# A change to a kernel

A Trainium2 kernel in raw Bass. Each change is traced through the code before it is run; then its result is given, and at the end why.

## The inputs

From the reference program:

~~~python
D_MODEL = 1024
BATCH = 1
SEQ = 256
DEPTH = 2
HEAD_DIM = 64
GROUP_HEADS = 4
GROUP_WIDTH = GROUP_HEADS * HEAD_DIM
N_GROUPS = 4
MIX_WIDTH = N_GROUPS * GROUP_WIDTH
ROPE_THETA = 10000.0
EPS = 1e-6
Q_BLOCK = 128
NEG = -1e30
MLA_Q_RANK = 192
MLA_KV_RANK = 128
MLA_NOPE = 64
MLA_ROPE = 32
MLA_V = 64
MLA_QK = MLA_NOPE + MLA_ROPE
SWA_KV_HEADS = 2
WINDOW = 128
MOBA_BLOCK = 256
MOBA_TOPK = 3
D_FF = 2816
CONV_WIDTH = 3
PLE_DIM = 256
SB_COLS = 3 * GROUP_WIDTH
MLA_COLS = MLA_Q_RANK + MLA_KV_RANK + MLA_ROPE
SWA_COLS = GROUP_WIDTH + 2 * SWA_KV_HEADS * HEAD_DIM
MOBA_COLS = 3 * GROUP_WIDTH
OFF_SB = 0
OFF_MLA = OFF_SB + SB_COLS
OFF_SWA = OFF_MLA + MLA_COLS
OFF_MOBA = OFF_SWA + SWA_COLS
N_IN = OFF_MOBA + MOBA_COLS
kernel_name = 'hybrid_parallel_head_groups_block'
_drawn_inputs = setup_inputs
def setup_inputs(seed: int = 0) -> dict:
    key = jax.random.key(seed)
    ks = jax.random.split(key, 32)
    f32 = jnp.float32
    def nrm(k, shape, fan_in):
        return jax.random.normal(k, shape, f32) * (fan_in ** -0.5)
    def gain(k, shape):
        return 1.0 + 0.05 * jax.random.normal(k, shape, f32)
    L = DEPTH
    return {
        'x': jax.random.normal(ks[0], (BATCH, SEQ, D_MODEL), f32),
        'p': jax.random.normal(ks[1], (DEPTH, BATCH, SEQ, PLE_DIM), f32),
        'positions': jnp.tile(jnp.arange(SEQ, dtype=jnp.int32)[None, :], (BATCH, 1)),
        'attn_norm': gain(ks[2], (L, D_MODEL)),
        'w_in': nrm(ks[3], (L, D_MODEL, N_IN), D_MODEL),
        'mla_q_norm': gain(ks[4], (L, MLA_Q_RANK)),
        'mla_w_uq': nrm(ks[5], (L, MLA_Q_RANK, GROUP_HEADS * MLA_QK), MLA_Q_RANK),
        'mla_kv_norm': gain(ks[6], (L, MLA_KV_RANK)),
        'mla_w_ukv': nrm(ks[7], (L, MLA_KV_RANK, GROUP_HEADS * (MLA_NOPE + MLA_V)), MLA_KV_RANK),
        'mla_q_gain': gain(ks[8], (L, MLA_QK)),
        'mla_k_gain': gain(ks[9], (L, MLA_QK)),
        'swa_q_gain': gain(ks[10], (L, HEAD_DIM)),
        'swa_k_gain': gain(ks[11], (L, HEAD_DIM)),
        'swa_sinks': 0.5 * jax.random.normal(ks[12], (L, GROUP_HEADS), f32),
        'moba_q_gain': gain(ks[13], (L, HEAD_DIM)),
        'moba_k_gain': gain(ks[14], (L, HEAD_DIM)),
        'group_norm': gain(ks[15], (L, MIX_WIDTH)),
        'w_o': nrm(ks[16], (L, MIX_WIDTH, D_MODEL), MIX_WIDTH * 2 * DEPTH),
        'ffn_norm': gain(ks[17], (L, D_MODEL)),
        'w_up': nrm(ks[18], (L, D_MODEL, 2 * D_FF), D_MODEL),
        'conv_w': nrm(ks[19], (L, CONV_WIDTH, 2 * D_FF), CONV_WIDTH),
        'conv_b': 0.01 * jax.random.normal(ks[20], (L, 2 * D_FF), f32),
        'w_down': nrm(ks[21], (L, D_FF, D_MODEL), D_FF * 2 * DEPTH),
        'ple_proj': nrm(ks[22], (L, PLE_DIM, D_MODEL), PLE_DIM * 2 * DEPTH),
        'ple_gate': nrm(ks[23], (L, D_MODEL, D_MODEL), D_MODEL),
    }
def setup_inputs(seed=0):
    import zlib
    import numpy as np
    out = dict(_drawn_inputs(seed))
    spreads = {}
    factors = {'mla_q_norm': 4.667,
     'mla_q_gain': 4.278,
     'mla_k_gain': 4.526,
     'swa_q_gain': 4.066,
     'swa_k_gain': 4.485,
     'swa_sinks': 64.0,
     'moba_q_gain': 4.8,
     'moba_k_gain': 4.567,
     'conv_b': 8.0}
    for name, (base, spread) in spreads.items():
        noise = np.random.default_rng([zlib.crc32(name.encode()), seed]).standard_normal(out[name].shape)
        drawn = base * np.exp(spread * noise) if base else spread * noise
        out[name] = __import__('jax').numpy.asarray(drawn.astype(out[name].dtype))
    for name, factor in factors.items():
        out[name] = (out[name] * factor).astype(out[name].dtype)
    return out
~~~

## The kernel

This version passes the check below. Parts that the changes do not touch are left out, as marked.

~~~python
from contextlib import ExitStack
import numpy as np
import concourse.bass as bass
from concourse import mybir
F32 = mybir.dt.float32
F32R = mybir.dt.float32r
BF16 = mybir.dt.bfloat16
I32 = mybir.dt.int32
ALU = mybir.AluOpType
ACT = mybir.ActivationFunctionType
AX = mybir.AxisListType
P = 128
D = 1024
SEQ = 256
DEPTH = 2
TT = SEQ // P
# ... lines 17 to 96 left out
PER_LAYER = {
# ... lines 98 to 106 left out
    "wo_done": 3, "x_mid": 4, "tap2": 4 * STEPS, "tap1": 4 * STEPS, "conv_done": 4 * STEPS,
    "low_half": 2 * STEPS, "up_summed": 2 * STEPS,
    "silu": STEPS, "prod": STEPS, "g_high": STEPS, "g_low": STEPS,
# ... lines 110 to 127 left out
def build(nc, x_in, p_cols, positions, w_in, w_uq, w_ukv, attn_cols, norm_gains,
          small_gains, w_o, w_up, conv_cols, w_down, ple_proj, ple_gate, out):
    with ExitStack() as ctx:
# ... lines 131 to 142 left out
        hT = sb("hT", [P, KT, SEQ])
        hT_hl = sb("hT_hl", [P, KT, 2, SEQ], F32R)
        hT_h, hT_l = hT_hl[:, :, 0], hT_hl[:, :, 1]
        gT_h = sb("gT_h", [P, 2, 2, SEQ], F32R)
        gT_l = sb("gT_l", [P, 2, 2, SEQ], F32R)
        with nc.sbuf_tensor("pT_l", [P, 2, SEQ], F32R) as pT_l:
            pass
        pT = sb("pT", [P, 2, SEQ])
        pT_h = sb("pT_h", [P, 2, SEQ], F32R)
        ng = sb("ng", [P, 2 * D])
        gcol = sb("gcol", [P, DEPTH, KT])
        rrow = sb("rrow", [P, SEQ])
        sg = sb("sg", [P, S_ALL])
        with nc.sbuf_tensor("uq_l", [P, 2, H * QK], F32R) as uq_l:
            pass
        uq = sb("uq", [P, 2, H * QK])
        uq_h = sb("uq_h", [P, 2, H * QK], F32R)
        with nc.sbuf_tensor("ukv_l", [P, H * 2 * HD], F32R) as ukv_l:
            pass
        ukv = sb("ukv", [P, H * 2 * HD])
        ukv_h = sb("ukv_h", [P, H * 2 * HD], F32R)
        conv = sb("conv", [P, 4, 2 * FT])
        ident = sb("ident", [P, P])
        ident_b = sb("ident_b", [P, P], BF16)
        causal = sb("causal", [P, P], BF16)
        above = sb("above", [P, P], BF16)
        neg_tri = sb("neg_tri", [P, P])
        neg_ones = sb("neg_ones", [P, P])
        neg_tri_r = sb("neg_tri_r", [P, P], F32R)
        neg_ones_r = sb("neg_ones_r", [P, P], F32R)
        inv_freq = sb("inv_freq", [P, HD // 2])
        pos_i = sb("pos_i", [P, TT], I32)
        pos_f = sb("pos_f", [P, TT])
        rope_c = sb("rope_c", [P, TT, HD])
        rope_s = sb("rope_s", [P, TT, HD])
        rope_c32 = sb("rope_c32", [P, TT, PE_DIM])
        rope_s32 = sb("rope_s32", [P, TT, PE_DIM])
        gc = sb("gc", [P, 4, TT, HD])
        gs = sb("gs", [P, 4, TT, HD])
        pr = sb("pr", [P, 2, TT, 512])
        rot = sb("rot", [P, TT, 512])
        lat = sb("lat", [P, 1280])
        kpe = sb("kpe", [P, TT, PE_DIM])
        tmp = sb("tmp", [P, 1024])
        mT = sb("mT", [P, 2, H, SEQ])
        qk_moba = sb("qk_moba", [P, H + 2, SEQ])
        qk_swa = sb("qk_swa", [P, H + 1, SEQ])
        qk_sb = sb("qk_sb", [P, H + 2, SEQ])
        v_moba = sb("v_moba", [P, TT, GW])
        v_swa = sb("v_swa", [P, TT, 2 * HD])
        v_sb = sb("v_sb", [P, TT, GW])
        with nc.sbuf_tensor("pb_r", [P, 1536], F32R) as pb_r:
            pass
        pb = sb("pb", [P, 1536])
        with nc.sbuf_tensor("pt_r", [P, 1536], F32R) as pt_r:
            pass
        pt = sb("pt", [P, 1536])
        st = sb("st", [P, ST_ALL])
        neg_half = sb("neg_half", [P, 16])
        ps = ctx.enter_context(nc.psum_tensor("ps", [P, 8, 512], F32))
        mk = hT[:].rearrange("p k n -> p (k n)")[:, 0:TT * H * QK].rearrange(
            "p (t h n) -> p t h n", t=TT, h=H)
        up_l = hT[:, 0:4, :]
        mq = lat[:, 0:768].rearrange("p (t h n) -> p t h n", t=TT, h=H)
        mkv = pr[:, 0].rearrange("p t (h n) -> p t h n", h=H)
        pp = [pr[:, t, half] for t in range(TT) for half in range(2)]
        sb_e, sb_sp = pb, pt
        cT_h, cT_l = (a[:, 0:768].rearrange("p (k n) -> p k n", k=3) for a in (pb_r, pt_r))
        sp_h = [gT_h[:, 0].rearrange("p k n -> p (k n)"), gT_h[:, 1].rearrange("p k n -> p (k n)"),
                gT_l[:, 0].rearrange("p k n -> p (k n)")]
        def mixed(high, g):
            return (gT_h if high else gT_l)[:, 0] if g == GROUP_ORDER[0] else (
                hT_h if high else hT_l)[:, 2 * g:2 * g + 2, :]
# ... lines 216 to 221 stand in the diff
        ffn_l_made = sem("ffn_l_made")
        w_used = sem("w_used")
        x_landed = [sem(f"x_landed{t}") for t in range(TT)]
        pos_landed = sem("pos_landed")
        gcol_landed = sem("gcol_landed")
        out_landed = sem("out_landed")
        consts_made = sem("consts_made")
        signs_made = sem("signs_made")
        rope_step, rope_arg, rope_sin = sem("rope_step"), sem("rope_arg"), sem("rope_sin")
        rope_done = sem("rope_done")
        dve_step, pool_step = sem("dve_step"), sem("pool_step")
        F = {name: sem(name) for name in PER_LAYER}
        block = ctx.enter_context(nc.Block())
        def load_small(eng, layer):
            eng.dma_start(sg[:], small_gains[layer].partition_broadcast(P)
                          ).then_inc(F["sg_landed"], 16)
            eng.dma_start(uq[:, 0, :], w_uq[layer][0:P, :]).then_inc(F["uq_landed"], 16)
            eng.dma_start(uq[0:QR - P, 1, :], w_uq[layer][P:QR, :]
                          ).then_inc(F["uq2_landed"], 16)
            eng.dma_start(ukv[:], w_ukv[layer]).then_inc(F["ukv_landed"], 16)
        def before(layer):
            return {name: layer * count for name, count in PER_LAYER.items()}
        def quarter(i):
            t, half = divmod(i, 2)
            return t, slice(half * 512, (half + 1) * 512)
        def stat(a, n=1):
            return st[:, a:a + n]
        def per_head(ap, width):
            return ap.unsqueeze(2).broadcast_to([P, ap.shape[1], width])
        def unit_done(eng, layer, u, turn=0):
            eng.wait_ge(w_used, turn * 6 + (layer * UNITS + u + 1 + RING))
        def highs(layer, u):
            return layer * (UNITS - len(WHOLE)) + u + 1 - len(WHOLE) if u >= U_FFN else (
                layer * (UNITS - len(WHOLE)) + LOWS[u + 1])
        def lows(layer, u):
            return layer * LOWS[U_POOL] + LOWS[u + 1]
        def ffn_lows(layer, u):
            return layer * (UNITS - U_POOL) + (u + 1 - U_POOL)
        @block.sync
        def _(sp):
            for t in range(TT):
                sp.dma_start(x[:, t, :], x_in[0, t * P:(t + 1) * P, :]).then_inc(x_landed[t], 16)
            for layer in range(DEPTH):
                base = before(layer)
                def load(src, u, turn=0):
                    slot, k = u % DEEP, src.shape[1]
                    if layer or u >= DEEP:
                        sp.wait_ge(w_used, turn * 6 + (layer * UNITS + u - DEEP + 1 + RING))
                    sp.dma_start(raw[:, slot, 0:COLS[u]].rearrange("p (k n) -> p k n", k=k),
                                 src).then_inc(raw_landed[slot], 16)
                def rows(w, k, n):
                    return w[layer][k * P:(k + n) * P, :].rearrange("(k p) n -> p k n", p=P)
                def load_up(s, half, u, turn=0):
                    w = w_up[layer].rearrange("(k p) n -> p k n", p=P)
                    load(w[:, :, bass.ds(s * 256 + half * DFF, 256)], u, turn)
                def load_down(s, u, turn=0):
                    load(w_down[layer][bass.ds(s * 256, 256), :].rearrange(
                        "(k p) n -> p k n", p=P), u, turn)
                for u, (c, w, k, n) in enumerate(WIN_PARTS):
                    load(rows(w_in, k, n)[:, :, c:c + w], u)
                    if layer == 0 and u == M_SB_K:
                        load_small(sp, 0)
                for n, (k, m) in enumerate(WO_ROWS):
                    load(rows(w_o, k, m), U_WO + n)
                load(rows(ple_proj, 0, 2), U_PROJ)
                for s in range(LOOP_FROM):
                    for half in range(2):
                        load_up(s, half, unit_gate(s) + half)
                    if s > 1:
                        load_down(s - 2, unit_gate(s) + 2)
# ... lines 292 to 421 left out
        def _(act):
# ... lines 423 to 427 left out
            for layer in range(DEPTH):
                base = before(layer)
                def high(u, turn=0, halves=False):
# ... lines 431 to 437 left out
                    if halves:
                        c = n // 2
                        act.activation(wh[:, u % RING, 0:c], raw[:, slot, 0:c], ACT.Copy
                                       ).then_inc(F["sbq_high"], 1)
                    act.activation(wh[:, u % RING, c:n], raw[:, slot, c:n], ACT.Copy
                                   ).then_inc(h_made, 1)
                def x_high(n, banks, quarters=range(4)):
                    for k in quarters:
# ... lines 446 to 453 left out
                        act.activation(hT_h[:, c[0], c[1]], src, ACT.Copy
                                       ).then_inc(F["xT_high"], 1)
                def copied(dst, src, ready, n, done, **kw):
# ... lines 457 to 460 left out
                    act.activation(dst, src, ACT.Copy, **kw).then_inc(F[done], 1)
# ... lines 462 to 512 left out
                if layer == 0:
                    act.wait_ge(consts_made, 12)
                    for o, t in ((neg_tri_r, neg_tri), (neg_ones_r, neg_ones)):
                        act.activation(o[:], t[:], ACT.Copy).then_inc(signs_made, 1)
# ... lines 517 to 539 left out
                for o, w in ((uq_h, uq), (ukv_h, ukv)):
                    act.activation(o[:], w[:], ACT.Copy).then_inc(F["up_high"], 1)
# ... lines 542 to 589 left out
                for b in range(3):
                    act.wait_ge(F["sb_soft"], base["sb_soft"] + b + 1)
                    act.activation(sp_h[b], sb_sp[:, b * 512:(b + 1) * 512], ACT.Copy
# ... lines 593 to 615 left out
                for t in range(TT):
                    for rows, heads in EVEN_ODD:
                        copied(qk_moba[rows, heads, t * P:(t + 1) * P],
                               ps[rows, t, 0:256].rearrange("p (k n) -> p k n", k=2),
                               "moba_T", 1 + t, "mobaT_ready")
                    copied(qk_moba[:, H:H + 2, t * P:(t + 1) * P],
                           ps[:, t, 256:512].rearrange("p (k n) -> p k n", k=2),
                           "moba_T", 1 + t, "mobaT_ready")
                high(11)
                for t in range(TT):
                    rooted(v_moba[:, t, :], ps[:, 2 + t, 0:256], t, "unit", M_MOBA_V, "v_ready")
                high(12)
                for t in range(TT):
                    for rows, heads in LOW_HIGH:
                        copied(qk_swa[rows, heads, t * P:(t + 1) * P],
                               ps[rows, 2 + t, 0:256].rearrange("p (k n) -> p k n", k=2),
                               "swa_T", 1 + t, "swaT_ready")
                    copied(qk_swa[:, H, t * P:(t + 1) * P], ps[:, 2 + t, 256:384],
                           "swa_T", 1 + t, "swaT_ready")
                group_squares(1)
                exps(1, RS_MOBA, DENS[1])
                group_mix(1)
                high(13)
                act.wait_ge(F["p_landed"], base["p_landed"] + 16)
                act.activation(pT_h[:], pT[:], ACT.Copy).then_inc(F["proj_high"], 1)
                act.wait_ge(raw_landed[U_PROJ % DEEP],
                            (layer * (UNITS // DEEP) + U_PROJ // DEEP + 1) * 16)
                act.activation(proj_h[:], raw[:, U_PROJ % DEEP, :], ACT.Copy
                               ).then_inc(F["proj_high"], 1)
                group_squares(2)
                exps(2, RS_SWA, DENS[2], GROUPED)
                act.wait_ge(F["sink_arg"], base["sink_arg"] + PARTS)
                act.activation(stat(SNK, 8), stat(SNK, 8), ACT.Exp).then_inc(F["sink_exp"], 1)
                group_mix(2)
                high(14)
                group_squares(3)
                high(U_FFN)
                group_mix(3)
                def pp_out(n):
                    copied(pp[n], ps[:, PROJ_BANKS[n], :], *(
                        ("proj_done", n + 1) if n < 3 else ("unit", U_PROJ)), "pp_ready")
                pp_out(0)
                pp_out(1)
                for i in range(4):
                    act.wait_ge(F["x_mid"], base["x_mid"] + i + 1)
                    x_square(i).then_inc(F["x_squared"], 1)
                pp_out(2)
                pp_out(3)
                x_high(4, AT_MIDDLE)
                high(U_FFN + 1)
                def mlp(s, par, this, u, turn=0):
                    early = isinstance(s, int) and s < 2
                    if isinstance(s, int) and s < 1:
                        high(u, turn)
                    if not early:
                        act.wait_ge(F["g_low"], base["g_low"] + s - 1)
                    for half in range(2):
                        unit_done(act, layer, this + half, turn)
                        if not (isinstance(s, int) and s < 1):
                            act.wait_ge(F["up_summed"], base["up_summed"] + (s - 1) * 2 + half + 1)
                        act.activation(up_l[:, 2 * half:2 * half + 2, :],
                                       ps[:, 4 + 2 * half:6 + 2 * half, SEQ:512], ACT.Copy
                                       ).then_inc(F["low_half"], 1)
                        if half == 0:
                            high(u + early, turn)
                        act.wait_ge(F["up_summed"], base["up_summed"] + s * 2 + half + 1)
                        for j in range(2):
                            f = bass.ds(s * 2 + (half * FT + j), 1)
                            act.activation(cv[par][:, 2 * half + j, :],
                                           ps[:, 4 + 2 * half + j, 0:SEQ],
                                           ACT.Identity, bias=conv[:, 3, f], scale=conv[:, 2, f]
# ... lines 687 to 700 stand in the diff
                    mlp(s, s % 2, unit_gate(s), unit_gate(s + 1))
                with act.Fori(0, LOOPS) as turn:
                    for j in range(2):
                        s = LOOP_FROM + j
                        mlp(turn * 2 + s, s % 2, unit_gate(s), unit_gate(s + 1), turn)
                high(U_GATE + 1)
                x_high(8, AT_GATE)
                for n in range(2, len(GATE_ROWS)):
                    high(U_GATE + n)
                if layer + 1 < DEPTH:
                    act.wait_ge(F["g_low"], base["g_low"] + STEPS)
                    act.wait_ge(raw_landed[M_MLA_B], ((layer + 1) * (UNITS // DEEP) + 1) * 16)
                    act.activation(pt_r[:, 0:COLS[M_MLA_B]], raw[:, M_MLA_B, 0:COLS[M_MLA_B]],
                                   ACT.Copy).then_inc(F["mla_high"], 1)
                for b in range(4):
                    t, c = quarter(b)
                    if b < 3:
                        act.wait_ge(F["gate_ready"], base["gate_ready"] + b + 1)
                    else:
                        unit_done(act, layer, UNITS - 1)
                    act.activation(hn[:, t, c], ps[:, b, :], ACT.Sigmoid
                                   ).then_inc(F["sigmoid"], 1)
                    if layer + 1 < DEPTH and b:
                        act.wait_ge(F["x_done"], base["x_done"] + b)
                        x_square(b - 1).then_inc(F["x_squared"], 1)
        @block.tensor
        def _(pe):
            pe.sem_inc(w_used, RING)
            pe.wait_ge(consts_made, 12)
            for layer in range(DEPTH):
                base = before(layer)
                def unit(u, turn=0):
                    if u in WHOLE:
                        pe.wait_ge(raw_landed[u % DEEP],
                                   (layer * (UNITS // DEEP) + u // DEEP + 1) * 16)
                    elif u < U_POOL:
                        pe.wait_ge(l_made, lows(layer, u))
                    else:
                        pe.wait_ge(ffn_l_made, turn * 6 + ffn_lows(layer, u))
                    return u % DEEP, u % RING
                def split_product(dst, a_h, a_l, b_h, b_l, start, stop):
                    pe.matmul(dst, a_h, b_h, start=start, stop=False, skip_group_check=True)
                    pe.matmul(dst, a_h, b_l, start=False, stop=False, skip_group_check=True)
                    return pe.matmul(dst, a_l, b_h, start=False, stop=stop,
                                     skip_group_check=True)
                def project_tile(u, t, banks, col, quarters=None, part=None):
                    (slot, high), (_, w, k0, n) = unit(u), WIN_PARTS[u]
                    if quarters is not None:
                        pe.wait_ge(F["hT_ready"], base["hT_ready"] + 2 * t + quarters + 1)
                    for i in part or range(n):
                        k, c, tok = k0 + i, slice(i * w, (i + 1) * w), slice(t * P, (t + 1) * P)
                        o = ps[:, banks[t], col:col + w]
                        if u in WHOLE:
                            mm = pe.matmul(o, hT[:, k, tok], raw[:, slot, c], start=k == 0,
                                           stop=k == KT - 1, skip_group_check=True)
                        else:
                            mm = split_product(o, hT_h[:, k, tok], hT_l[:, k, tok],
                                               wh[:, high, c], wl[:, slot, c], k == 0,
                                               k == KT - 1)
                    if t == TT - 1 and i == n - 1:
                        mm.then_inc(w_used, 1)
                def project(u, banks, col):
                    for t in range(TT):
                        project_tile(u, t, banks, col)
                def project_T(u, bank, columns=range(2), blocks=range(KT), halves=False):
                    slot, high = (u % DEEP, u % RING) if halves else unit(u)
                    for j in columns:
                        for k in blocks:
                            c = slice(k * 256 + j * P, k * 256 + (j + 1) * P)
                            mm = split_product(ps[:, bank, j * 256:(j + 1) * 256],
                                               wh[:, high, c], wl[:, slot, c], hT_h[:, k, :],
# ... lines 772 to 804 left out
                def scores(g, q, k, prev_mask, order=PAIRED):
# ... lines 806 to 813 left out
                    def tile_1(heads, bank):
                        for i, h in enumerate(heads):
                            o = ps[:, bank, i * 256:(i + 1) * 256]
                            pe.matmul(o, q(h)[:, P:SEQ], k(h)[:, 0:SEQ], start=(i == 0),
# ... lines 818 to 928 left out
                for i, h in enumerate(PAIRED):
                    o = ps[:, 6, h * P:(h + 1) * P]
                    pe.matmul(o, qk_sb[:, H + h // 2, P:SEQ], qk_sb[:, h, P:SEQ],
# ... lines 932 to 1022 left out
                            mm.then_inc(F["wo_done"], 1)
                    if b == 3:
                        mm.then_inc(w_used, 1)
                pe.wait_ge(F["mT_ready"], base["mT_ready"] + 4)
                scores(0, lambda h: mT[0:QK, 0, h, :], lambda h: mT[0:QK, 1, h, :], None)
                pe.wait_ge(F["moba_qk"], base["moba_qk"] + 1)
                for t in range(TT):
                    for j in range(4):
                        mm = pe.transpose(ps[:, t, j * P:(j + 1) * P], rot[:, t, j * P:(j + 1) * P],
                                          ident[:])
                    mm.then_inc(F["moba_T"], 1)
                pe.wait_ge(F["pr_ready"], base["pr_ready"] + 6)
                pe.wait_ge(F["v_ready"], base["v_ready"] + 4)
                project_tile(M_MOBA_V, 0, (2, 3), 0)
                group_T(0)
                project_tile(M_MOBA_V, 1, (2, 3), 0, part=range(0, 4))
                probs_T(0)
                project_tile(M_MOBA_V, 1, (2, 3), 0, part=range(4, KT))
                pe.wait_ge(F["mix_low"], base["mix_low"] + 1)
                pv(0, lambda h, k: mkv[:, k, h, NOPE:], 7)
                pe.wait_ge(F["v_ready"], base["v_ready"] + 6)
                pe.wait_ge(F["swa_qk"], base["swa_qk"] + 1)
                for t in range(TT):
                    for j in range(3):
                        mm = pe.transpose(ps[:, 2 + t, j * P:(j + 1) * P],
                                          pr[:, 1, t, j * P:(j + 1) * P], ident[:])
                    mm.then_inc(F["swa_T"], 1)
                pe.wait_ge(F["mobaT_ready"], base["mobaT_ready"] + 6)
                scores(1, lambda h: qk_moba[:, h, :], lambda h: qk_moba[:, H + h // 2, :], None)
                project_out(0, (0, 1))
                pe.wait_ge(F["swaT_ready"], base["swaT_ready"] + 6)
                project_out(0, (2,))
                group_T(1)
                project_out(0, (3,))
                probs_T(1)
                pe.wait_ge(F["mix_low"], base["mix_low"] + 2)
                pv(1, lambda h, k: v_moba[:, k, h * HD:(h + 1) * HD], 7)
                scores(2, lambda h: qk_swa[:, h, :], lambda h: qk_swa[:, H, :], above, GROUPED)
                project_out(1, (0, 1, 2))
                group_T(2)
                project_out(1, (3,))
                probs_T(2)
                pe.wait_ge(F["mix_low"], base["mix_low"] + 3)
                pv(2, lambda h, k: v_swa[:, k, (h // 2) * HD:(h // 2 + 1) * HD], 7,
                   GROUPED)
                project_out(2)
                project_out(3)
                def project_p(n):
                    slot, _ = unit(U_PROJ)
                    t, half = divmod(n, 2)
                    for k in range(2):
                        c = slice(k * D + half * 512, k * D + half * 512 + 512)
                        tok = slice(t * P, (t + 1) * P)
                        mm = split_product(ps[:, PROJ_BANKS[n], :], pT_h[:, k, tok],
                                           pT_l[:, k, tok], proj_h[:, c], wl[:, slot, c],
                                           k == 0, k == 1)
                    if n < 3:
                        mm.then_inc(F["proj_done"], 1)
                    else:
                        mm.then_inc(w_used, 1)
                pe.wait_ge(F["proj_low"], base["proj_low"] + 2)
                project_p(0)
                group_T(3)
                project_p(1)
                pe.wait_ge(F["mix_ready"], base["mix_ready"] + 4)
                project_out(4)
                project_p(2)
                project_p(3)
                x_T(hn, AT_MIDDLE, ("hn_ready", 0), free="pp_ready")
                def up(s, u, turn=0, first=False):
# ... lines 1093 to 1099 stand in the diff
                                    for k in range(KT)]
                            if first and half == 0 and j == 0:
                                pe.wait_ge(F["xT_low"], base["xT_low"] + 5)
                                for k, c in enumerate(cols):
                                    if k % 4 == 0:
                                        pe.wait_ge(F["xT_high"], base["xT_high"] + 7 + k // 4)
                                    pe.matmul(ps[:, bank, 0:SEQ], wl[:, slot, c], hT_h[:, k, :],
                                              start=k == 0, stop=False, skip_group_check=True)
                                for k, c in enumerate(cols):
                                    if k % 4 == 0:
                                        pe.wait_ge(F["xT_low"], base["xT_low"] + 7 + k // 4)
                                    pe.matmul(ps[:, bank, :], wh[:, high, c],
                                              hT_hl[:, k].rearrange("p a n -> p (a n)"),
                                              start=False, stop=k == KT - 1,
                                              skip_group_check=True)
                                continue
                            for k, c in enumerate(cols):
                                pe.matmul(ps[:, bank, :], wh[:, high, c],
                                          hT_hl[:, k].rearrange("p a n -> p (a n)"),
                                          start=k == 0, stop=False, skip_group_check=True)
                            for k, c in enumerate(cols):
                                mm = pe.matmul(ps[:, bank, 0:SEQ], wl[:, slot, c], hT_h[:, k, :],
                                               start=False, stop=k == KT - 1,
                                               skip_group_check=True)
                        mm.then_inc(w_used, 1)
                def down(s, par, u, first=False, last=False, turn=0):
# ... lines 1126 to 1131 stand in the diff
                up(1, unit_gate(1))
                up(2, unit_gate(2))
                down(0, 0, unit_gate(2) + 2, first=True)
                with pe.Fori(0, LOOPS) as turn:
                    for j in range(2):
                        s = LOOP_FROM + j
                        up(turn * 2 + s, unit_gate(s), turn)
                        down(turn * 2 + (s - 2), s % 2, unit_gate(s) + 2, turn=turn)
                down(STEPS - 2, 1, U_AFTER)
                down(STEPS - 1, 0, U_AFTER + 1, last=True)
                x_T(x, AT_GATE, ("x_mlp", 0))
                slot, high = unit(U_GATE)
                for t in range(TT):
                    tok = slice(t * P, (t + 1) * P)
                    pe.wait_ge(F["xT_high"], base["xT_high"] + 8 + 2 * t + 1)
                    for half in range(2):
                        o = ps[:, 2 * t + half, :]
                        for k in range(GATE_ROWS[0][1]):
                            c = slice(k * D + half * 512, k * D + half * 512 + 512)
                            pe.matmul(o, hT_h[:, k, tok], wh[:, high, c], start=k == 0,
                                      stop=False, skip_group_check=True)
                            pe.matmul(o, hT_h[:, k, tok], wl[:, slot, c], start=False,
                                      stop=False, skip_group_check=True)
                    pe.wait_ge(F["xT_low"], base["xT_low"] + 8 + 2 * t + 2)
                    for half in range(2):
                        o = ps[:, 2 * t + half, :]
                        for k in range(GATE_ROWS[0][1]):
                            c = slice(k * D + half * 512, k * D + half * 512 + 512)
                            mm = pe.matmul(o, hT_l[:, k, tok], wh[:, high, c], start=False,
                                           stop=False, skip_group_check=True)
                mm.then_inc(w_used, 1)
                wide(U_GATE + 1, GATE_ROWS[1][1], GATE_ROWS[1][0], hT_h, hT_l, False, False)
                def gate(n, t, half):
                    (k0, m), (slot, high), b = GATE_ROWS[n], unit(U_GATE + n), 2 * t + half
                    tok = slice(t * P, (t + 1) * P)
                    for k in range(m):
                        c = slice(k * D + half * 512, k * D + half * 512 + 512)
                        mm = split_product(ps[:, b, :], hT_h[:, k0 + k, tok],
                                           hT_l[:, k0 + k, tok], wh[:, high, c],
                                           wl[:, slot, c], False, k0 + k == KT - 1)
                    return mm
                for n in range(2, len(GATE_ROWS)):
                    for half in range(2):
                        mm = gate(n, 0, half)
                        if n == len(GATE_ROWS) - 1:
                            mm.then_inc(F["gate_ready"], 1)
                for half in range(2):
                    for n in range(2, len(GATE_ROWS)):
                        mm = gate(n, 1, half)
                        if half == 1:
                            mm.then_inc(w_used, 1)
                    if half == 0:
                        mm.then_inc(F["gate_ready"], 1)
        @block.vector
        def _(dve):
            tt, stt, ts = dve.tensor_tensor, dve.scalar_tensor_tensor, dve.tensor_scalar
            rope_steps = [0]
            steps = [0]
            def rope_chained(ins):
                rope_steps[0] += 1
                ins.then_inc(rope_step, 1)
                dve.wait_ge(rope_step, rope_steps[0])
            def chained(ins):
                steps[0] += 1
                ins.then_inc(dve_step, 1)
                dve.wait_ge(dve_step, steps[0])
            def rope_angles():
                dve.wait_ge(pos_landed, 16)
                rope_chained(dve.tensor_copy(pos_f[:], pos_i[:]))
                dve.wait_ge(consts_made, 7)
# ... lines 1202 to 1235 left out
            for layer in range(DEPTH):
# ... lines 1237 to 1419 left out
                def sb_rooted(rows, heads, bank, scale):
                    c = ps[rows, bank, :].rearrange("p (k n) -> p k n", k=2)
                    stt(qk_sb[rows, heads, :], c, scale,
                        rrow[rows].unsqueeze(1).broadcast_to([rows.stop - rows.start, 2, SEQ]),
# ... lines 1424 to 1473 left out
                       ).then_inc(F["sp_low"], 1)
                low(8)
                keys_scaled(ST_B, H, 5)
                chained(rotate(3, GW, H))
                rotated(H, "moba_qk")
                low(9)
                low(10)
                dve.wait_ge(F["pv_ready"], base["pv_ready"] + 1)
                dve.tensor_copy(group_cols(hn, 0),
                                ps[:, 3, :].rearrange("p (t n) -> p t n", t=TT)
                                ).then_inc(F["group_out"], 1)
                dve.wait_ge(F["squared"], base["squared"] + 7)
                head_sums(ST_S, 2, tmp2, 4)
                row_max(0, RS_MLA)
                keys_scaled(ST_S, 2, 6)
                dve.wait_ge(F["ng_landed"], base["ng_landed"] + 16)
                group_norm(0)
                dve.wait_ge(F["moba_T"], base["moba_T"] + 2)
                rotate(0, 0, H)
                chained(rotate(1, GW, 2))
                probs_out(0)
                rotated(2, "swa_qk")
                divided(1, 7, DENS[0], 2)
                low(11)
                row_max(1, RS_MOBA)
                low(12)
                group_norm(1)
                probs_out(1)
                divided(2, 7, DENS[1], 3)
                row_max(2, RS_SWA, GROUPED, S_SINK)
                low(13)
                group_norm(2)
                probs_out(2)
                dve.wait_ge(F["probs_ready"], base["probs_ready"] + 24)
                dve.wait_ge(F["sink_exp"], base["sink_exp"] + 1)
                chained(tt(stat(DENS[2], 8), stat(DENS[2], 8), stat(SNK, 8), ALU.add))
                divided(3, 7, DENS[2], 4)
                low(14)
                dve.wait_ge(F["proj_high"], base["proj_high"] + 2)
                tt(pT_l[:], pT[:], pT_h[:].bitcast(F32), ALU.subtract).then_inc(F["proj_low"], 1)
                tt(wl[:, U_PROJ % DEEP, :], raw[:, U_PROJ % DEEP, :], proj_h[:].bitcast(F32),
                   ALU.subtract).then_inc(F["proj_low"], 1)
                group_norm(3)
                group_low(3)
                low(U_FFN)
                def add_to_x(name, unit, done):
                    for b in range(4):
                        t, c = quarter(b)
                        if b < 3:
                            dve.wait_ge(F[name], base[name] + b + 1)
                        else:
                            unit_done(dve, layer, unit)
                        tt(x[:, t, c], x[:, t, c], ps[:, b, :], ALU.add).then_inc(F[done], 1)
                add_to_x("wo_done", U_PROJ - 1, "x_mid")
                norm(1)
                x_low(4, AT_MIDDLE)
                low(U_FFN + 1)
                def mlp(s, par):
                    for half in range(2):
                        pair = slice(2 * half, 2 * half + 2)
                        dve.wait_ge(F["low_half"], base["low_half"] + s * 2 + half + 1)
                        up_s = ps[:, 4 + 2 * half:6 + 2 * half, 0:SEQ]
                        tt(up_s, up_s, up_l[:, pair, :], ALU.add).then_inc(F["up_summed"], 1)
                        dve.wait_ge(F["up_summed"], base["up_summed"] + s * 2 + half + 1)
                        for tap, name, before in ((1, "tap1", "tap2"), (0, "conv_done", "tap1")):
                            d = 2 - tap
                            for i in (2 * half, 2 * half + 1):
                                f = bass.ds(s * 2 + (half * FT + i - 2 * half), 1)
                                o = cv[par][:, i, d:SEQ]
                                dve.wait_ge(F[before], base[before] + s * 4 + i + 1)
                                stt(o, ps[:, 4 + i, 0:SEQ - d], conv[:, tap, f], o, ALU.mult,
# ... lines 1545 to 1551 stand in the diff
                       ).then_inc(F["g_low"], 1)
                dve.wait_ge(F["conv_landed"], base["conv_landed"] + 16)
                for s in range(LOOP_FROM):
                    mlp(s, s % 2)
                with dve.Fori(0, LOOPS) as turn:
                    for j in range(2):
                        mlp(turn * 2 + (LOOP_FROM + j), (LOOP_FROM + j) % 2)
                add_to_x("down_done", U_AFTER + 1, "x_mlp")
                x_low(8, AT_GATE)
                if layer + 1 < DEPTH:
                    dve.wait_ge(F["mla_high"], base["mla_high"] + 1)
                    n = COLS[M_MLA_B]
                    tt(wl[:, M_MLA_B, 0:n], raw[:, M_MLA_B, 0:n], pt_r[:, 0:n].bitcast(F32),
                       ALU.subtract).then_inc(F["mla_low"], 1)
                for b in range(4):
                    t, c = quarter(b)
                    dve.wait_ge(F["sigmoid"], base["sigmoid"] + b + 1)
                    tt(hn[:, t, c], pp[b], hn[:, t, c], ALU.mult
                       ).then_inc(F["ple_term"], 1)
                    dve.wait_ge(F["ple_term"], base["ple_term"] + b + 1)
                    tt(x[:, t, c], x[:, t, c], hn[:, t, c], ALU.add).then_inc(F["x_done"], 1)
                    if layer + 1 < DEPTH and b == 2:
                        turned(layer + 1, 0)
                        turned(layer + 1, 1)
def kernel(x, p, positions, attn_norm, w_in, mla_q_norm, mla_w_uq, mla_kv_norm, mla_w_ukv,
           mla_q_gain, mla_k_gain, swa_q_gain, swa_k_gain, swa_sinks, moba_q_gain, moba_k_gain,
           group_norm, w_o, ffn_norm, w_up, conv_w, conv_b, w_down, ple_proj, ple_gate):
    import concourse.bacc as bacc
    from concourse.bass_utils import run_bass_kernel_spmd
    a = {k: np.asarray(v) for k, v in locals().items() if k not in ("bacc", "run_bass_kernel_spmd")}
    norm_gains = np.concatenate([a["attn_norm"], a["ffn_norm"], a["group_norm"]], axis=1)
    attn_cols = a["attn_norm"].reshape(DEPTH, KT, P).transpose(2, 0, 1)
    small = np.concatenate([a[n] for n in (
        "swa_q_gain", "swa_k_gain", "moba_q_gain", "moba_k_gain", "mla_q_gain", "mla_k_gain",
        "mla_q_norm", "mla_kv_norm", "swa_sinks")], axis=1)
    taps = a["conv_w"].reshape(DEPTH, 3, 2 * FT, P).transpose(0, 3, 1, 2)
    bias = a["conv_b"].reshape(DEPTH, 1, 2 * FT, P).transpose(0, 3, 1, 2)
    conv_cols = np.concatenate([taps, bias], axis=2)
    p_cols = a["p"][:, 0].transpose(0, 2, 1).reshape(DEPTH, PLE // P, P, SEQ).transpose(0, 2, 1, 3)
    arrays = {"x_in": a["x"], "p_cols": p_cols, "positions": a["positions"].reshape(TT, P).T, "w_in": a["w_in"],
              "w_uq": a["mla_w_uq"], "w_ukv": a["mla_w_ukv"], "attn_cols": attn_cols, "norm_gains": norm_gains,
              "small_gains": small, "w_o": a["w_o"], "w_up": a["w_up"], "conv_cols": conv_cols,
              "w_down": a["w_down"], "ple_proj": a["ple_proj"], "ple_gate": a["ple_gate"]}
    arrays = {k: np.ascontiguousarray(v) for k, v in arrays.items()}
    nc = bacc.Bacc("TRN2", target_bir_lowering=False, num_devices=1,
                   dynamic_dma_scratch_size=1024)
    args = [nc.dram_tensor(k, v.shape, mybir.dt.from_np(v.dtype), kind="ExternalInput").ap()
            for k, v in arrays.items()]
    out = nc.dram_tensor("out", (1, SEQ, D), F32, kind="ExternalOutput").ap()
    build(nc, *args, out)
    r = run_bass_kernel_spmd(nc, [arrays], core_ids=[0])
    return r.results[0]["out"]
~~~

## The check

Each version is built for the chip and then run in the instruction-level simulator with its race detector on. The run must end, and the outputs must be finite and agree with the reference within bounds. A version can fail by a data race, a semaphore race, a deadlock, NaN or inf, wrong values, a read of memory that it has not written, or a refusal by the build. The simulator fills memory that was never written with NaN and refuses most reads of bytes that still belong to an earlier tile.

## Change 1, to the kernel above

~~~diff
--- before.py
+++ after.py
@@ -216,6 +216,10 @@
         cv = [pb[:, 0:1024].rearrange("p (a n) -> p a n", a=4),
               pt[:, 0:1024].rearrange("p (a n) -> p a n", a=4)]
         tmp2 = tmp[:].rearrange("p (t n) -> p t n", t=TT)
+        def gated(s):
+            if isinstance(s, int) and s < 2:
+                return ps[:, 2 * s:2 * s + 2, 0:SEQ]
+            return ps[:, 6:8, SEQ:512]
         raw_landed = [sem(f"raw_landed{n}") for n in range(DEEP)]
         h_made = sem("h_made")
         l_made = sem("l_made")
@@ -687,14 +691,14 @@
                                            ).then_inc(F["tap2"], 1)
                     if not early:
                         high(u + 1, turn)
-                    act.wait_ge(F["conv_done"], base["conv_done"] + s * 4 + 2)
-                    act.activation(cv[par][:, 0:2, :], cv[par][:, 0:2, :], ACT.Silu
+                    act.wait_ge(F["conv_done"], base["conv_done"] + s * 4 + (2 if early else 4))
+                    act.activation(gated(s), cv[par][:, 0:2, :], ACT.Silu
                                    ).then_inc(F["silu"], 1)
                     high(u + 2, turn)
                     act.wait_ge(F["prod"], base["prod"] + s + 1)
                     if not (isinstance(s, int) and s < 2):
                         unit_done(act, layer, this + 2, turn)
-                    act.activation(gT_h[:, par], cv[par][:, 0:2, :], ACT.Copy
+                    act.activation(gT_h[:, par], gated(s), ACT.Copy
                                    ).then_inc(F["g_high"], 1)
                 act.wait_ge(F["conv_landed"], base["conv_landed"] + 16)
                 for s in range(LOOP_FROM):
@@ -1093,7 +1097,11 @@
                     for half in range(2):
                         slot, high = unit(u + half, turn)
                         if not (isinstance(s, int) and s < 1):
-                            pe.wait_ge(F["conv_done"], base["conv_done"] + (s - 1) * 4 + 2 * half + 2)
+                            if half == 0 or isinstance(s, int) and s < 3:
+                                pe.wait_ge(F["conv_done"],
+                                           base["conv_done"] + (s - 1) * 4 + 2 * half + 2)
+                            else:
+                                pe.wait_ge(F["g_low"], base["g_low"] + s)
                         for j in range(2):
                             bank = 4 + 2 * half + j
                             cols = [slice(k * 256 + j * P, k * 256 + (j + 1) * P)
@@ -1126,6 +1134,7 @@
                     pe.wait_ge(F["g_low"], base["g_low"] + s + 1)
                     if first:
                         pe.wait_ge(F["x_mid"], base["x_mid"] + 4)
+                        pe.wait_ge(F["g_low"], base["g_low"] + 2)
                     wide(u, 2, 0, gT_h[:, par], gT_l[:, par], first, last,
                          name="down_done" if last else None, turn=turn)
                 up(0, unit_gate(0), first=True)
@@ -1545,7 +1554,7 @@
                                     ALU.add).then_inc(F[name], 1)
                     dve.wait_ge(F["silu"], base["silu"] + s + 1)
                     dve.wait_ge(F["conv_done"], base["conv_done"] + s * 4 + 4)
-                    g = cv[par][:, 0:2, :]
+                    g = gated(s)
                     tt(g, g, cv[par][:, 2:4, :], ALU.mult).then_inc(F["prod"], 1)
                     dve.wait_ge(F["g_high"], base["g_high"] + s + 1)
                     tt(gT_l[:, par], g, gT_h[:, par].bitcast(F32), ALU.subtract
~~~

### Trace

1. The hunks, in order.
 - Helper: adds `gated(s)`. An int s below 2 gives `ps[:, 2 * s:2 * s + 2, 0:SEQ]` (banks 0-1 for s=0, banks 2-3 for s=1); any other s gives `ps[:, 6:8, SEQ:512]`.
 - ACT `mlp`: the Silu output moves from `cv[par][:, 0:2, :]` to `gated(s)`. Its `conv_done` wait becomes `s * 4 + 4` when not early. The `gT_h` copy reads `gated(s)`.
 - PE `up`: half 1 with s not an int below 3 waits `g_low >= base + s` in place of `conv_done`.
 - PE `down`: with `first`, an added wait on `g_low >= base + 2`.
 - DVE `mlp`: `g = gated(s)`, so the product and the `gT_l` subtraction use PSUM.

2. Operand legality. Silu reads SBUF and writes fp32 `[P, 2, 256]` to PSUM, which ScalarE may do with a 4-byte dtype. `tt(g, g, cv[par][:, 2:4, :], ALU.mult)` has one PSUM input and one SBUF input, and the `gT_l` subtraction reads PSUM g and SBUF `gT_h`. The Trainium skill's PSUM page allows VectorE at most one tensor input from PSUM, so both hold. GpSimd takes no part in these accesses. The view of two banks has the same form as `up_s` and as the source of the `up_l` copy. All operands have shape [P, 2, 256].

3. Loop constants. The printed calls `up(0)`, `up(1)`, `up(2)`, `down(0)` and then `s = LOOP_FROM + j` give LOOP_FROM = 3. D_FF 2816 over 256 gives STEPS 11, so steps 3..10 run in four turns of two. In the loop s is a register expression, so `isinstance(s, int)` is false: `gated` gives banks 6-7 and `up` takes the `g_low` branch. In the prologue step 2 is an int that is not below 2, so it also gives banks 6-7; `up(1)` and `up(2)` keep `conv_done`.

4. Step 0, banks 0-1: can the Silu write meet the w_o sums there? DVE reads banks 0-3 in `add_to_x("wo_done", ...)`, incrementing `x_mid`. ACT waited on `x_mid` up to `base + 4` in the loop `for i in range(4)` before `mlp(0)`. Those adds are therefore complete, and the matmuls before them. Which banks PROJ_BANKS and AT_MIDDLE name is not printed, but `x_T` is given `free="pp_ready"`, and the first `up` waits on `xT_high` and `xT_low` through `7 + k // 4`, at most 8. The Silu follows `conv_done`, which follows that `up`, so the middle-transpose reads precede it whichever banks they use.

5. Step 1, banks 2-3, and the end of both early tiles. The next PE writer of banks 0-3 is `down(0, ..., first=True)`. Does it wait for the last read? DVE's last read of `gated(1)` is the subtraction that increments `g_low` to base + 2. The added `pe.wait_ge(F["g_low"], base["g_low"] + 2)` covers exactly that; `gated(0)` ended at base + 1. While these tiles live, PE runs `up(1)` and `up(2)`, which touch banks 4-7 only. The existing wait `s + 1` = 1 alone would have left banks 2-3 open, and the new line closes it.

6. Step 2, banks 6-7 columns 256:512. Those columns hold the high-times-low product for half 1, which ACT copies to `up_l` with `low_half`. Is that copy finished before Silu overwrites them? DVE waits on `low_half`, increments `up_summed`, then the convolution increments `conv_done`; Silu waits `conv_done >= base + 2*4 + 4 = 12`. The chain is semaphore by semaphore. The same wait puts DVE's tap reads of banks 6-7 before the write, so there is no bank collision with them. With the earlier count of 10, DVE could still be in banks 6-7; 12 excludes this.

7. Inside a step: Silu increments `silu`; DVE waits `silu >= s + 1`, multiplies, increments `prod`; ACT waits `prod`, copies and increments `g_high`; DVE waits `g_high`, subtracts and increments `g_low`. Each of these accesses to banks 6-7 is handed over by a semaphore, so ACT and DVE do not meet in them.

8. Next writer of banks 6-7: `up(3)` half 1 waits `g_low >= base + 3`, meaning steps 0..2 are finished. Middle trip: `up(6)` waits 6, steps 0..5. Last: `up(10)` waits 10, steps 0..9. The dropped `conv_done` wait is implied, since DVE waits on `conv_done` `s * 4 + 4` before the product of the same step. `up(2)` half 1 runs on `conv_done` of step 1, fine because `gated(1)` is in banks 2-3. Half 0 writes banks 4-5, where no g lies. `wide` fills the four output quarters read as `ps[:, b, :]`, banks 0-3.

9. ACT of step s+1 can begin while DVE subtracts for step s. Its first reads are banks 4-5. Its reads of banks 6-7 follow `unit_done(act, layer, this + half, turn)` for half 1, which follows the `g_low(s)` wait on PE. No overlap.

10. Does the new wait close a cycle? `g_low(s)` needs ACT's `gT_h` copy, which for s >= 2 waits `unit_done(this + 2)`, that is `down(s-2)`. PE order is `up(3), down(1), up(4)`, so `down(s-2)` precedes `up(s+1)`. For step 2 it needs `down(0)`, which needs `g_low` 2 only; step 1 is early and takes no `unit_done` of a down unit. No cycle there.

11. A second possible cycle: `high(u + 2, turn)` sits between Silu and the copy, and must get a ring slot. RING and the wait inside `high` are left out. If RING were 2, unit u+2 would need unit u, the half 0 of `up(s+1)`, released by its own `then_inc(w_used, 1)` before half 1's `g_low` wait. Half 0 needs only `conv_done` of 2 in step s, already reached. `high(u + 1)` would need `down(s-2)`, already ordered earlier. RING 1 is ruled out by the passing code: in step 0, `high(u + early)` for half 1 of `up(1)` would need half 0 of `up(1)`, which needs `conv_done` 2 that ACT has not yet made possible. Larger rings wait on older units. The cycle does not form.

12. `cv` reuse. Step s+2 writes `cv[par]` after ACT's wait on `g_low >= base + s + 1`, so Silu's read and DVE's read of `cv[par][:, 2:4]` at step s are over. `cv[par][:, 0:2]` is now only read after the taps, so no reader expects the in-place result: all former readers use `gated(s)`. The fp32 values are unchanged.

13. Tail: `down(STEPS - 1)` waits `g_low` 11, so the last PSUM g is drained before PE goes on to the gate. The new waits only compare counts raised by DVE alone; no clear or second incrementer enters among the printed lines.

14. No fault was found. The riskiest access is Silu into banks 6-7 while PE moves to the next `up`; `pe.wait_ge(F["g_low"], base["g_low"] + s)` closes it on one side and `conv_done` 4 on the other. Some risk remains in the omitted `high`, `wide` and bank tables. The forecast is a pass.

Verdict before the run: it passes the check (chance of passing: 92 in 100).

### Result

The version passed the check.

## Why change 1 passed

A near version failed with a data race:

~~~text
PsumBankConflict: PSUM bank conflict (core 0): DVE READ(ps) and the earlier Activation WRITE(ps) both use PSUM bank 6, partitions 0-31, and nothing orders them: the earlier instruction is Activation instruction #172 and engine DVE is only synchronized with Activation instructions through #169.
Prior Instruction I-1014 : ACT Activation wait:S[conv_done]>=10 out=[dt.float32@ps_set+3328:[[4096, 128], [512, 2], [1, 256]]] in=[dt.float32@pb_set:[[1536, 128], [1, 512]], 0, 1, 0] func=ActivationFunctionType.Silu  update:S[silu]++1
[cut]
~~~

From that version to this one:

~~~diff
--- before.py
+++ after.py
@@ -692,5 +692,5 @@
                     if not early:
                         high(u + 1, turn)
-                    act.wait_ge(F["conv_done"], base["conv_done"] + s * 4 + 2)
+                    act.wait_ge(F["conv_done"], base["conv_done"] + s * 4 + (2 if early else 4))
                     act.activation(gated(s), cv[par][:, 0:2, :], ACT.Silu
                                    ).then_inc(F["silu"], 1)
~~~

It holds because step 2 is the first step whose `gated(s)` is `ps[:, 6:8, SEQ:512]`, the banks that DVE still reads for the half 1 taps through `ps[:, 4 + i, 0:SEQ - d]`, i = 2 and 3. The columns differ, but the banks are the same.

The line that keeps it right is `base["conv_done"] + s * 4 + (2 if early else 4)`. At step 2 it waits for 12, so all four final taps of the step have completed, and with them the last DVE reads of banks 6-7 before Silu writes there. Early steps may wait for 2, since their tiles lie in banks 0-3.

The near version had `s * 4 + 2`. Its message shows `wait:S[conv_done]>=10`, which is 2 * 4 + 2, and an output at `ps_set+3328`, which is 6 * 512 + 256: Silu of step 2. Ten covers half 0 only. The conflicting DVE read is likely a half 1 tap; the message names bank 6 and the engine.

The rule, from the PSUM page of the Trainium skill and the message: two engines must be ordered by bank and quadrant, not by column. Afterwards `silu`, `prod`, `g_high` and `g_low` hand the tile on, and PE's `g_low` wait holds back its next write there.

The trace in hindsight. The forecast was right, and step 6 decided it: 12 excludes the DVE tap reads that 10 would leave open. That is the very difference from the near version.

Step 9 says half 1 "follows the `g_low(s)` wait on PE"; this is so only for `up(3)` onward. `up(1)` and `up(2)` wait on `conv_done`, harmless because those g tiles lie in banks 0-3.

Step 12 says `cv[par][:, 0:2]` is "only read after the taps"; the taps also read `o` in place, which does not alter its conclusion.

Step 11 (ring slots) and step 8 (banks of `wide`) rested on left-out lines; the pass settles for the simulator that no deadlock or reported bank conflict arises. No chip run is shown.

To carry over. When an intermediate tile moves into unused columns of a PSUM bank that another engine still reads, check that the wait before the first write counts every access to that bank, not only the producers of the operand.
